# A change to a kernel

A Trainium2 kernel in Tile for eight cores. Each change is traced through the code before it is run; then its result is given, and at the end why.

## The inputs

From the reference program:

~~~python
D_MODEL = 1024
BATCH = 1
SEQ = 1024
DEPTH = 1
N_MIXERS = 2
N_META = 16
FOX_HEADS = 16
FOX_HEAD_DIM = D_MODEL // FOX_HEADS
FOX_Q_BLOCK = 128
HGRN_EXPAND = 128
HGRN_HEADS = D_MODEL // HGRN_EXPAND
HGRN_DK = HGRN_EXPAND
HGRN_DV = D_MODEL // HGRN_HEADS
HGRN_CHUNK = 64
FFN_HIDDEN = -(-8 * D_MODEL // (3 * 256)) * 256
N_FOX = (DEPTH + N_MIXERS - 1) // N_MIXERS
N_HGRN = DEPTH // N_MIXERS
EPS = 1e-6
kernel_name = "fox_hgrn2_interleaved_meta_trunk"
_drawn_inputs = setup_float32
def setup_float32(seed: int = 0) -> dict:
    key = jax.random.key(0)
    ks = jax.random.split(key, 18)
    D = D_MODEL
    nrm = lambda k, shape, fan: jax.random.normal(k, shape, jnp.float32) * fan ** -0.5
    gain = lambda k, shape: 1.0 + 0.02 * jax.random.normal(k, shape, jnp.float32)
    return {
        "x": jax.random.normal(ks[0], (BATCH, SEQ, D), jnp.float32),
        "meta_tokens": jax.random.normal(ks[1], (N_META, D), jnp.float32),
        "attn_norm": gain(ks[2], (DEPTH, D)),
        "ffn_norm": gain(ks[3], (DEPTH, D)),
        "final_norm": gain(ks[4], (D,)),
        "fox_w_in": nrm(ks[5], (N_FOX, D, 4 * D + FOX_HEADS), D),
        "fox_b_f": jax.random.uniform(ks[6], (N_FOX, FOX_HEADS), jnp.float32, 1.0, 4.0),
        "fox_q_norm": gain(ks[7], (N_FOX, FOX_HEAD_DIM)),
        "fox_k_norm": gain(ks[8], (N_FOX, FOX_HEAD_DIM)),
        "fox_w_out": nrm(ks[9], (N_FOX, D, D), D),
        "hgrn_w_in": nrm(ks[10], (N_HGRN, D, 4 * D), D),
        "hgrn_lower_bounds": 0.1 * jax.random.normal(ks[11], (DEPTH, D), jnp.float32),
        "hgrn_g_norm": gain(ks[12], (N_HGRN, HGRN_DV)),
        "hgrn_w_out": nrm(ks[13], (N_HGRN, D, D), D),
        "ffn_w_in": nrm(ks[14], (DEPTH, D, 2 * FFN_HIDDEN), D),
        "ffn_w_out": nrm(ks[15], (DEPTH, FFN_HIDDEN, D), FFN_HIDDEN),
    }
def setup_float32(seed=0):
    import zlib
    import numpy as np
    out = dict(_drawn_inputs(seed))
    spreads = {}
    factors = {'meta_tokens': 3.561,
     'attn_norm': 8.0,
     'ffn_norm': 4.117,
     'final_norm': 2.873,
     'fox_q_norm': 8.0,
     'fox_k_norm': 8.0}
    for name, (base, spread) in spreads.items():
        noise = np.random.default_rng([zlib.crc32(name.encode()), seed]).standard_normal(out[name].shape)
        drawn = base * np.exp(spread * noise) if base else spread * noise
        out[name] = __import__('jax').numpy.asarray(drawn.astype(out[name].dtype))
    for name, factor in factors.items():
        out[name] = (out[name] * factor).astype(out[name].dtype)
    return out
def setup_inputs():
    return {k: jnp.asarray(v).astype(jnp.bfloat16) for k, v in setup_float32(0).items()}
~~~

## The kernel

This version passes the check below. Lines that stand in the diff are not repeated here, as marked.

~~~python
import concourse.bass as bass
import concourse.tile as tile
from concourse import mybir
BF, F16, F32 = mybir.dt.bfloat16, mybir.dt.float16, mybir.dt.float32
ACT = mybir.ActivationFunctionType
ALU = mybir.AluOpType
AX = mybir.AxisListType
D = 1024
KT = 8
NT = 8
HID = 2816
HB = 22
EPS = 1e-6
NA = 69
CS = 16.0
def input_shard_spec():
    return {}
def kernel(tc, ins, outs):
    nc = tc.nc
    pid = nc.sync.partition_id()
    x = ins["x"][0]
    meta = ins["meta_tokens"]
    w_in = ins["fox_w_in"][0]
    out = outs[0][0]
    cpool = tc.sbuf_pool(name="const", bufs=1)
# ... lines 26 to 41 stand in the diff
        xm = cp.tile([16, D], BF, name="xm")
        nc.scalar.dma_start(out=xm[:], in_=meta[:, :])
        gqk = cp.tile([64, 2], BF, name="gqk")
# ... lines 45 to 50 stand in the diff
            nc.sync.dma_start(out=wraw[:, :, s * 128:(s + 1) * 128],
                              in_=w_src[:, :, s, bass.ds(pid * 128, 128)])
        load_x(nc.sync, 2, 2)
        nc.sync.dma_start(
            out=wraw[:, :, 512:514],
            in_=w_in[:, bass.ds(pid * 2 + 4 * D, 2)].rearrange("(kt p) n -> p kt n", p=128))
        bfb = cp.tile([128, 2], BF, name="bfb")
        nc.sync.dma_start(out=bfb[:], in_=ins["fox_b_f"][0:1, bass.ds(pid * 2, 2)].broadcast_to([128, 2]))
        load_x(nc.sync, 4, 2)
        load_x(nc.sync, 6, 2)
        wfi_src = ins["ffn_w_in"][0].rearrange("(kt p) n -> p kt n", p=128)
        wfo_src = ins["ffn_w_out"][0].rearrange("(b p) n -> p b n", p=128)
        wo_src = ins["fox_w_out"][0].rearrange("(kt p) n -> p kt n", p=128)
        wfi, wfo, wo = {}, [], []
# ... lines 65 to 84 stand in the diff
        xown = cp.tile([128, D], BF, name="xown")
        nc.sync.dma_start(out=xown[:], in_=x[bass.ds(pid * 128, 128), :])
        for b in range(4, HB, 4):
            load_wfi(b)
        gfin = cp.tile([128, D], BF, name="gfin")
        nc.sync.dma_start(out=gfin[:], in_=ins["final_norm"].rearrange("(o n) -> o n", o=1).broadcast_to([128, D]))
        for b in range(0, HB, 4):
            load_rows(wfo_src, wfo, b, min(HB, b + 4))
        ones_f = cp.tile([128, 128], F32, name="ones_f")
        nc.gpsimd.memset(ones_f[:], 1.0)
        ident = cp.tile([128, 128], F16, name="ident")
        identb = cp.tile([128, 128], BF, name="identb")
        for t in (ident, identb):
            nc.gpsimd.affine_select(out=t[:], in_=ones_f[:], pattern=[[-1, 128]], compare_op=ALU.is_equal,
                                    fill=0.0, base=0, channel_multiplier=1)
        upper = cp.tile([128, 128], F32, name="upper")
        nc.gpsimd.affine_select(out=upper[:], in_=ones_f[:], pattern=[[1, 128]], compare_op=ALU.is_ge,
                                fill=0.0, base=0, channel_multiplier=-1)
        zero_f = cp.tile([128, 128], F32, name="zero_f")
        nc.gpsimd.memset(zero_f[:], 0.0)
        mqk = cp.tile([128, 128], BF, name="mqk")
        nc.gpsimd.affine_select(out=mqk[:], in_=zero_f[:], pattern=[[-1, 128]], compare_op=ALU.is_ge,
                                fill=-1e30, base=0, channel_multiplier=1)
        mkq = cp.tile([128, 128], BF, name="mkq")
        nc.gpsimd.affine_select(out=mkq[:], in_=zero_f[:], pattern=[[1, 128]], compare_op=ALU.is_ge,
                                fill=-1e30, base=0, channel_multiplier=-1)
        expo = cp.tile([128, 4], F32, name="expo")
        nc.gpsimd.memset(expo[:], -0.5)
        def rstd(out_ap, ss_ap, n, cols):
            p = ss_ap.shape[0]
            tmp = wk.tile([128, 4], F32, name="rs_tmp", tag="rs_tmp", bufs=4)
            nc.gpsimd.tensor_scalar(out=tmp[0:p, 0:cols], in0=ss_ap, scalar1=1.0 / n, scalar2=EPS, op0=ALU.mult, op1=ALU.add)
            nc.gpsimd.tensor_tensor(out=out_ap, in0=tmp[0:p, 0:cols], in1=expo[0:p, 0:cols], op=ALU.pow)
        g1 = cp.tile([128, KT], F32, name="g1")
        g2b = cp.tile([128, KT], BF, name="g2b")
        fbuf = cp.tile([128, 9, 2], F32, name="fbuf")
        nc.vector.memset(fbuf[:, 0, :], 1e4)
        logf = cp.tile([128, 9, 2], F32, name="logf")
        cneg = cp.tile([128, 9, 2], F32, name="cneg")
        vaug = cp.tile([128, 9, 130], BF, name="vaug")
        nc.vector.memset(vaug[:, :, 64:65], 1.0)
        qk = cp.tile([128, 9, 4, 72], F16, name="qk")
        nc.gpsimd.memset(qk[:, :, 0:2, 64:66], 0.0)
        nc.gpsimd.memset(qk[:, :, 0:2, 66:69], CS)
        nc.gpsimd.memset(qk[:, :, 2:4, 64:66], CS)
        kgain = cp.tile([128, 1], F32, name="kgain")
# ... lines 131 to 144 stand in the diff
        sig = cp.tile([128, 8, 128], F32, name="sig")
        obuf = cp.tile([128, 8, 128], BF, name="obuf")
# ... lines 147 to 155 stand in the diff
            r = wk.tile([128, 3], F32, name="r", tag="r", bufs=6)
            rstd(r[0:p, 0:1], ss[0:p, :], D, 1)
            nc.gpsimd.tensor_scalar(out=r[0:p, 1:2], in0=ss[0:p, :], scalar1=EPS / D, scalar2=EPS * EPS, op0=ALU.mult, op1=ALU.add)
# ... lines 159 to 178 stand in the diff
            nc.vector.reduce_sum(s4[0:p, :], sq[0:p], axis=AX.X)
            r4 = wk.tile([128, 4], F32, name="r4", tag="r4", bufs=3)
# ... lines 181 to 197 stand in the diff
            nc.scalar.activation(out=la[:, 0:n, :], in_=z, func=ACT.Abs)
# ... lines 199 to 205 stand in the diff
            for s in range(1, i + 1):
                a = max(lo - s, 0)
                shifts.append((a + s, a, i + 1 - s - a))
            for j, (o0, a, m) in enumerate(shifts):
                nc.tensor.matmul(pcv[:, o0:o0 + m, :], lhsT=ones_f[:], rhs=logf[:, a:a + m, :], start=False, stop=(j == len(shifts) - 1))
            cn = cneg[:, lo:i + 1, :]
            nc.vector.tensor_scalar(out=cn, in0=pcv[:, lo:i + 1, :], scalar1=-1.0 / CS, scalar2=None, op0=ALU.mult)
            for lv in range(3):
                kc = qk[:, lo:i + 1, 2:4, 66 + lv]
# ... lines 215 to 309 stand in the diff
            for i4 in range(4):
                i = 4 * c + i4
# ... lines 312 to 358 stand in the diff
            inc = cc.remote_dma_broadcast_einops(orow[:], oT[:].rearrange("p (s t) -> p s t", s=8), remote_sem=recv, rearrange="R p S t -> S p R t")
# ... lines 360 to 370 stand in the diff
                jk = wk.tile([128, 512], BF, name="jk2", tag="jk2", bufs=1)
                nc.scalar.activation(out=jk[:], in_=src[:, a, :], func=ACT.Square, accum_out=ss2[:, a:a + 1])
            st = wk.tile([128, 1], F32, name="st", tag="st", bufs=2)
            nc.vector.tensor_tensor(out=st[:], in0=ss2[:, 0:1], in1=ss2[:, 1:2], op=ALU.add)
            rr = wk.tile([128, 1], F32, name="rr", tag="rr", bufs=2)
            rstd(rr[:], st[:], D, 1)
            return rr
# ... lines 378 to 384 stand in the diff
        nc.vector.tensor_tensor(out=hfT[:], in0=pt[:].rearrange("p (k t) -> p k t", t=128),
                                in1=g2b[:].unsqueeze(2).broadcast_to([128, KT, 128]), op=ALU.mult)
# ... lines 387 to 413 stand in the diff
~~~

## The check

Each version is built for the chip and then run in the instruction-level simulator with its race detector on. The run must end, and the outputs must be finite and agree with the reference within bounds. A version can fail by a data race, a semaphore race, a deadlock, NaN or inf, wrong values, a read of memory that it has not written, or a refusal by the build. The simulator fills memory that was never written with NaN and refuses most reads of bytes that still belong to an earlier tile. Tile gives a tile its slot at its first write; tiles of one tag take their slots in the order in which the code first writes them, while other ready work may be reordered; a deadlock over slots is found when the kernel is built.

## Change 1, to the kernel above

~~~diff
--- before.py
+++ after.py
@@ -26,16 +26,15 @@
     work = tc.sbuf_pool(name="work", bufs=2)
     pp = tc.psum_pool(name="psum", bufs=1)
     with cpool as cp, work as wk, pp as ps:
-        def big():
-            return ps.tile([128, 2, 512], F32, name="big", tag="big", bufs=3)
-        def small(dt=F32):
-            n = 512 if dt == F32 else 1024
-            return ps.tile([128, n], dt, name="small", tag="small", bufs=2)
-        xg = [cp.tile([128, 4, D], BF, name="w8", tag="w8", bufs=14) for _ in range(2)]
+        def bank(dt=F32):
+            return ps.tile([128, 512 if dt == F32 else 1024], dt, name="bk", tag="bk", bufs=6)
+        xg = [cp.tile([128, 4, D], BF, name="w8", tag="w8", bufs=16) for _ in range(2)]
         xt = [xg[i // 4][:, i % 4, :] for i in range(NT)]
         def load_x(eng, i, n):
             eng.dma_start(out=xg[i // 4][:, i % 4:i % 4 + n, :],
                           in_=x[i * 128:(i + n) * 128, :].rearrange("(j p) d -> p j d", p=128))
+        warm = cp.tile([1, 1], F32, name="warm")
+        nc.vector.memset(warm[:], 1.0)
         load_x(nc.scalar, 0, 2)
         g12 = cp.tile([16, 128], BF, name="g12")
         nc.scalar.dma_start(out=g12[0:8, :], in_=ins["attn_norm"][0].rearrange("(kt p) -> kt p", p=128))
@@ -45,6 +44,7 @@
         nc.gpsimd.dma_start(out=gqk[:, 0:1], in_=ins["fox_q_norm"][0].rearrange("(p o) -> p o", o=1))
         nc.gpsimd.dma_start(out=gqk[:, 1:2], in_=ins["fox_k_norm"][0].rearrange("(p o) -> p o", o=1))
         nc.gpsimd.dma_start(out=g12[8:16, :], in_=ins["ffn_norm"][0].rearrange("(kt p) -> kt p", p=128))
+        nc.scalar.activation(out=warm[:], in_=warm[:], func=ACT.Ln)
         wraw = cp.tile([128, KT, 514], BF, name="wraw", tag="wraw_act")
         w_src = w_in[:, 0:4 * D].rearrange("(kt p) (s c) -> p kt s c", p=128, s=4)
         for s in range(4):
@@ -65,20 +65,24 @@
         def load_wfi(b):
             if b < 20:
                 for a, o in enumerate((0, HID)):
-                    t = cp.tile([128, KT, 512], BF, name="w8", tag="w8", bufs=14)
+                    t = cp.tile([128, KT, 512], BF, name="w8", tag="w8", bufs=16)
                     nc.sync.dma_start(out=t[:], in_=wfi_src[:, :, o + b * 128:o + b * 128 + 512])
                     for j in range(4):
                         wfi[a, b + j] = (t, j * 128)
                 return
-            t = cp.tile([128, KT, 512], BF, name="w8", tag="w8", bufs=14)
+            t = cp.tile([128, KT, 512], BF, name="w8", tag="w8", bufs=16)
             for a, o in enumerate((0, HID)):
                 nc.sync.dma_start(out=t[:, :, a * 256:(a + 1) * 256], in_=wfi_src[:, :, o + 20 * 128:o + 22 * 128])
                 for j in range(2):
                     wfi[a, 20 + j] = (t, a * 256 + j * 128)
         def load_rows(src, lst, b, e):
-            t = cp.tile([128, 4, D], BF, name="w8", tag="w8", bufs=14)
+            t = cp.tile([128, 4, D], BF, name="w8", tag="w8", bufs=16)
             nc.sync.dma_start(out=t[:, 0:e - b, :], in_=src[:, b:e, :])
             lst.extend((t, j) for j in range(e - b))
+        hT = [cp.tile([128, 4, D], BF, name="w8", tag="w8", bufs=16) for _ in range(2)]
+        for t in hT:
+            nc.vector.memset(t[:, 0, 0:1], 0.0)
+        hTm = cp.tile([128, KT, 16], BF, name="hTm")
         load_wfi(0)
         load_rows(wo_src, wo, 0, 4)
         load_rows(wo_src, wo, 4, 8)
@@ -131,14 +135,12 @@
         nc.gpsimd.memset(kgain[:], 1.0)
         wg = cp.tile([128, KT, 514], F16, name="wg", tag="wg_hy")
         def gains(k0, dst):
-            pt = small(BF)
+            pt = bank(BF)
             nc.tensor.transpose(pt[:, 0:16], g12[:], identb[0:16, 0:16])
             nc.vector.tensor_copy(dst[:], pt[:, k0:k0 + 8])
-        def scale_w():
+        def scale_w(c0, c1):
             for kt in range(KT):
-                nc.vector.tensor_scalar(out=wg[:, kt, :], in0=wraw[:, kt, :], scalar1=g1[:, kt:kt + 1], scalar2=None, op0=ALU.mult)
-            nc.vector.scalar_tensor_tensor(out=kgain[0:64, :], in0=gqk[:, 0:1], scalar=0.125, in1=gqk[:, 1:2], op0=ALU.mult, op1=ALU.mult)
-        hT = cp.tile([128, KT, 1040], BF, name="hT", tag="hT_every")
+                nc.vector.tensor_scalar(out=wg[:, kt, c0:c1], in0=wraw[:, kt, c0:c1], scalar1=g1[:, kt:kt + 1], scalar2=None, op0=ALU.mult)
         qT = [cp.tile([NA, 1024], F16, name=f"qT{h}", tag=f"qT{h}") for h in range(2)]
         kT = [cp.tile([NA, 1024], F16, name=f"kT{h}", tag=f"kT{h}") for h in range(2)]
         kTm = cp.tile([NA, 2, 16], F16, name="kTm")
@@ -147,9 +149,13 @@
         oT = cp.tile([128, 1024], BF, name="oT")
         st_ = {}
         def tile_of(i):
-            return (xm, 16, 1024) if i == 0 else (xt[i - 1], 128, (i - 1) * 128)
+            return (xm, 16) if i == 0 else (xt[i - 1], 128)
+        def xT(i, kt, n=1):
+            if i == 0:
+                return hTm[:, kt:kt + n, :]
+            return hT[kt // 4][:, kt % 4:kt % 4 + n, (i - 1) * 128:i * 128]
         def a_stat(i):
-            xx, p, t0 = tile_of(i)
+            xx, p = tile_of(i)
             junk = wk.tile([128, D], BF, name="junk", tag="junk", bufs=1)
             ss = wk.tile([128, 1], F32, name="ss", tag="ss", bufs=4)
             nc.scalar.activation(out=junk[0:p, :], in_=xx[0:p, :], func=ACT.Square, accum_out=ss[0:p, :])
@@ -159,20 +165,19 @@
             nc.gpsimd.tensor_scalar(out=r[0:p, 2:3], in0=r[0:p, 0:1], scalar1=-1.0, scalar2=None, op0=ALU.mult)
             st_["r", i] = r
         def a_transpose(i):
-            xx, p, t0 = tile_of(i)
-            bv = small(BF)[:].rearrange("p (k t) -> p k t", t=128)
+            xx, p = tile_of(i)
+            bv = bank(BF)[:].rearrange("p (k t) -> p k t", t=128)
             for kt in range(KT):
                 nc.tensor.transpose(bv[:, kt, 0:p], xx[0:p, kt * 128:(kt + 1) * 128], identb[0:p, 0:p])
-            nc.vector.tensor_copy(hT[:, 0:4, t0:t0 + p], bv[:, 0:4, 0:p])
-            nc.scalar.copy(hT[:, 4:8, t0:t0 + p], bv[:, 4:8, 0:p])
-        def a_proj(i):
-            xx, p, t0 = tile_of(i)
+            nc.vector.tensor_copy(xT(i, 0, 4), bv[:, 0:4, 0:p])
+            nc.scalar.copy(xT(i, 4, 4), bv[:, 4:8, 0:p])
+        def a_projqk(i):
+            p = tile_of(i)[1]
             r = st_["r", i]
-            pj = big()
-            for a, (c0, c1) in enumerate(((0, 384), (384, 514))):
-                for kt in range(KT):
-                    nc.tensor.matmul(pj[0:p, a, 0:c1 - c0], lhsT=hT[:, kt, t0:t0 + p], rhs=wg[:, kt, c0:c1], start=(kt == 0), stop=(kt == KT - 1))
-            pj4 = pj[0:p, 0, 0:256].rearrange("p (a d) -> p a d", d=64)
+            pj = bank()
+            for kt in range(KT):
+                nc.tensor.matmul(pj[0:p, 0:256], lhsT=xT(i, kt), rhs=wg[:, kt, 0:256], start=(kt == 0), stop=(kt == KT - 1))
+            pj4 = pj[0:p, 0:256].rearrange("p (a d) -> p a d", d=64)
             sq = wk.tile([128, 4, 64], F32, name="sq", tag="sq", bufs=2)
             nc.scalar.activation(out=sq[0:p], in_=pj4, func=ACT.Square)
             s4 = wk.tile([128, 4], F32, name="s4", tag="s4", bufs=3)
@@ -181,17 +186,23 @@
             tmp = wk.tile([128, 4], F32, name="rs_tmp", tag="rs_tmp", bufs=4)
             nc.gpsimd.tensor_scalar(out=tmp[0:p, :], in0=s4[0:p, :], scalar1=1.0 / 64, scalar2=r[0:p, 1:2], op0=ALU.mult, op1=ALU.add)
             nc.gpsimd.tensor_tensor(out=r4[0:p, :], in0=tmp[0:p, :], in1=expo[0:p, :], op=ALU.pow)
+            st_["p", i] = (pj4, r4)
+        def a_projv(i):
+            p = tile_of(i)[1]
+            r = st_["r", i]
+            pj = bank()
+            for kt in range(KT):
+                nc.tensor.matmul(pj[0:p, 0:258], lhsT=xT(i, kt), rhs=wg[:, kt, 256:514], start=(kt == 0), stop=(kt == KT - 1))
             nc.vector.tensor_scalar(out=vaug[0:p, i, :].rearrange("p (h d) -> p h d", d=65)[:, :, 0:64],
-                                    in0=pj[0:p, 0, 256:384].rearrange("p (h d) -> p h d", d=64), scalar1=r[0:p, 0:1], scalar2=None, op0=ALU.mult)
-            nc.vector.scalar_tensor_tensor(out=fbuf[0:p, i, :], in0=pj[0:p, 1, 128:130], scalar=r[0:p, 0:1], in1=bfb[0:p, :], op0=ALU.mult, op1=ALU.add)
+                                    in0=pj[0:p, 0:128].rearrange("p (h d) -> p h d", d=64), scalar1=r[0:p, 0:1], scalar2=None, op0=ALU.mult)
+            nc.vector.scalar_tensor_tensor(out=fbuf[0:p, i, :], in0=pj[0:p, 256:258], scalar=r[0:p, 0:1], in1=bfb[0:p, :], op0=ALU.mult, op1=ALU.add)
             if i:
-                nc.scalar.activation(out=sig[:, i - 1, :], in_=pj[0:p, 1, 0:128], func=ACT.Exp, scale=r[0:p, 2:3])
-            st_["p", i] = (pj4, r4)
+                nc.scalar.activation(out=sig[:, i - 1, :], in_=pj[0:p, 128:256], func=ACT.Exp, scale=r[0:p, 2:3])
         def a_norm(i):
             p = tile_of(i)[1]
             pj4, r4 = st_["p", i]
             nc.vector.tensor_tensor(out=qk[0:p, i, :, 0:64], in0=pj4, in1=r4[0:p, :].unsqueeze(2).broadcast_to([p, 4, 64]), op=ALU.mult)
-        def a_cumsum(lo, i):
+        def a_logf(lo, i):
             n = i + 1 - lo
             z = fbuf[:, lo:i + 1, :]
             la = wk.tile([128, 5, 2], F32, name="la", tag="la", bufs=2)
@@ -199,7 +210,8 @@
             nc.scalar.activation(out=la[:, 0:n, :], in_=la[:, 0:n, :], func=ACT.Exp, scale=-1.0)
             nc.scalar.activation(out=la[:, 0:n, :], in_=la[:, 0:n, :], func=ACT.Ln, bias=1.0)
             nc.vector.scalar_tensor_tensor(out=logf[:, lo:i + 1, :], in0=z, scalar=0.0, in1=la[:, 0:n, :], op0=ALU.min, op1=ALU.subtract)
-            pc = small()
+        def a_cumsum(lo, i):
+            pc = bank()
             pcv = pc[:, 0:18].rearrange("p (a h) -> p a h", h=2)
             nc.tensor.matmul(pcv[:, lo:i + 1, :], lhsT=upper[:], rhs=logf[:, lo:i + 1, :], start=True, stop=False)
             shifts = []
@@ -215,95 +227,97 @@
                 nc.vector.tensor_copy(kc, cn)
                 if lv < 2:
                     nc.vector.tensor_tensor(out=cn, in0=cn, in1=kc, op=ALU.subtract)
-        def a_qkT(lo):
-            if lo == 0:
-                pt = small(F16)
-                for h in range(2):
-                    nc.tensor.transpose(pt[0:NA, h * 16:(h + 1) * 16], qk[0:16, 0, 2 + h, 0:NA], ident[0:16, 0:16])
-                nc.vector.tensor_scalar(out=kTm[:].rearrange("p h t -> p (h t)"), in0=pt[0:NA, 0:32], scalar1=kgain[0:NA, :], scalar2=None, op0=ALU.mult)
-            g0 = 0 if lo == 0 else 512
+        def a_kTm():
+            nc.vector.scalar_tensor_tensor(out=kgain[0:64, :], in0=gqk[:, 0:1], scalar=0.125, in1=gqk[:, 1:2], op0=ALU.mult, op1=ALU.mult)
+            pt = bank(F16)
             for h in range(2):
-                for side in (0, 1):
-                    pt = small(F16)
-                    for j in range(4):
-                        ti = 1 + g0 // 128 + j
-                        nc.tensor.transpose(pt[0:NA, j * 128:(j + 1) * 128], qk[:, ti, side * 2 + h, 0:NA], ident[:])
-                    if side:
-                        nc.vector.tensor_scalar(out=kT[h][:, g0:g0 + 512], in0=pt[0:NA, 0:512], scalar1=kgain[0:NA, :], scalar2=None, op0=ALU.mult)
-                    else:
-                        nc.scalar.copy(qT[h][:, g0:g0 + 512], pt[0:NA, 0:512])
+                nc.tensor.transpose(pt[0:NA, h * 16:(h + 1) * 16], qk[0:16, 0, 2 + h, 0:NA], ident[0:16, 0:16])
+            nc.vector.tensor_scalar(out=kTm[:].rearrange("p h t -> p (h t)"), in0=pt[0:NA, 0:32], scalar1=kgain[0:NA, :], scalar2=None, op0=ALU.mult)
+        def a_qT(g, h):
+            pt = bank(F16)
+            for j in range(4):
+                nc.tensor.transpose(pt[0:NA, j * 128:(j + 1) * 128], qk[:, 1 + 4 * g + j, h, 0:NA], ident[:])
+            nc.scalar.copy(qT[h][:, g * 512:g * 512 + 512], pt[0:NA, 0:512])
+        def a_kT(g, h):
+            pt = bank(F16)
+            for j in range(4):
+                nc.tensor.transpose(pt[0:NA, j * 128:(j + 1) * 128], qk[:, 1 + 4 * g + j, 2 + h, 0:NA], ident[:])
+            nc.vector.tensor_scalar(out=kT[h][:, g * 512:g * 512 + 512], in0=pt[0:NA, 0:512], scalar1=kgain[0:NA, :], scalar2=None, op0=ALU.mult)
         def gate(g):
             s = sig[:, 4 * g:4 * g + 4, :]
             nc.scalar.activation(out=s, in_=s, func=ACT.Ln, bias=1.0)
             nc.scalar.activation(out=s, in_=s, func=ACT.Exp, scale=-1.0)
         def p1(h, c):
-            mx = wk.tile([128, 4], F32, name="mx", tag="mx", bufs=2)
-            mxm = wk.tile([128, 4], F32, name="mxm", tag="mxm", bufs=2)
-            pm = small()
+            mx = wk.tile([128, 4, 4], F32, name="mx", tag="mx", bufs=2)
+            pm = bank()
             for j in range(4):
                 i = 4 * c + j
                 nc.tensor.matmul(pm[:, j * 16:(j + 1) * 16], lhsT=qT[h][:, i * 128:(i + 1) * 128], rhs=kTm[:, h, :], start=True, stop=True)
-            nc.vector.reduce_max(mxm[:], pm[:, 0:64].rearrange("p (j k) -> p j k", k=16), axis=AX.X)
+            nc.vector.reduce_max(mx[:, :, 0], pm[:, 0:64].rearrange("p (j k) -> p j k", k=16), axis=AX.X)
+            yield
             for j in range(4):
                 i = 4 * c + j
-                b = big()
-                bf_ = b[:].rearrange("p a n -> p (a n)")
                 n = (i + 1) * 128
                 lq = qT[h][:, i * 128:(i + 1) * 128]
                 for a in range(0, n, 512):
                     e = min(n, a + 512)
-                    nc.tensor.matmul(bf_[:, a:e], lhsT=lq, rhs=kT[h][:, a:e], start=True, stop=e != n)
-                nc.tensor.matmul(bf_[:, n - 128:n], lhsT=identb[:], rhs=mqk[:], start=False, stop=True)
-                nc.vector.reduce_max(mx[:, j:j + 1], bf_[:, 0:n], axis=AX.X)
-            nc.vector.tensor_tensor(out=mx[:], in0=mx[:], in1=mxm[:], op=ALU.max)
+                    b = bank()
+                    nc.tensor.matmul(b[:, 0:e - a], lhsT=lq, rhs=kT[h][:, a:e], start=True, stop=e != n)
+                    if e == n:
+                        nc.tensor.matmul(b[:, e - a - 128:e - a], lhsT=identb[:], rhs=mqk[:], start=False, stop=True)
+                    nc.vector.reduce_max(mx[:, j, 1 + a // 512:2 + a // 512], b[:, 0:e - a], axis=AX.X)
+                    yield
+            m = wk.tile([128, 4], F32, name="m", tag="m", bufs=2)
+            nc.vector.reduce_max(m[:], mx[:, :, 0:2 + c], axis=AX.X)
             nm = wk.tile([128, 4, 2], F16, name="nm", tag="nm", bufs=2)
-            nc.vector.tensor_scalar(out=nm[:, :, 0], in0=mx[:], scalar1=-1.0 / CS, scalar2=None, op0=ALU.mult)
-            nc.vector.scalar_tensor_tensor(out=nm[:, :, 1], in0=mx[:], scalar=-1.0 / CS, in1=nm[:, :, 0], op0=ALU.mult, op1=ALU.subtract)
-            pt = small(F16)
+            nc.vector.tensor_scalar(out=nm[:, :, 0], in0=m[:], scalar1=-1.0 / CS, scalar2=None, op0=ALU.mult)
+            nc.vector.scalar_tensor_tensor(out=nm[:, :, 1], in0=m[:], scalar=-1.0 / CS, in1=nm[:, :, 0], op0=ALU.mult, op1=ALU.subtract)
+            yield
+            pt = bank(F16)
             for j in range(4):
                 nc.tensor.transpose(pt[64:66, j * 128:(j + 1) * 128], nm[:, j, :], ident[:])
             nc.vector.tensor_copy(qT[h][64:66, c * 512:(c + 1) * 512], pt[64:66, 0:512])
         def p2(h, c):
             v0 = 64 * h
-            po = small()
+            po = ps.tile([128, 512], F32, name="po", tag="po", bufs=2)
             pov = po[:].rearrange("p (i n) -> p i n", n=128)
-            def pv(j, w, q0, off):
-                kp = w.shape[0]
-                for i4 in range(q0 // 128, 4):
-                    nc.tensor.matmul(pov[:, i4, 0:65], lhsT=w[:, off + i4 * 128 - q0:off + i4 * 128 - q0 + 128],
-                                     rhs=vaug[0:kp, j, v0:v0 + 65], start=(j == 0 and i4 == 0), stop=(j == 4 * c + 3 and i4 == 3))
-            b = big()
-            nc.tensor.matmul(b[0:16, 0, :], lhsT=kTm[:, h, :], rhs=qT[h][:, c * 512:(c + 1) * 512], start=True, stop=True)
+            qc = qT[h][:, c * 512:(c + 1) * 512]
+            n_left = [14 + 16 * c]
+            def pv(parts):
+                for (j, w, q0, off) in parts:
+                    kp = w.shape[0]
+                    for i4 in range(q0 // 128, 4):
+                        n_left[0] -= 1
+                        nc.tensor.matmul(pov[:, i4, 0:65], lhsT=w[:, off + i4 * 128 - q0:off + i4 * 128 - q0 + 128],
+                                         rhs=vaug[0:kp, j, v0:v0 + 65], start=(j == 0 and i4 == 0), stop=(n_left[0] == 0))
+            b = bank()
+            nc.tensor.matmul(b[0:16, :], lhsT=kTm[:, h, :], rhs=qc, start=True, stop=True)
             pTm = wk.tile([16, 512], BF, name="pTm", tag="pTm", bufs=2)
-            nc.scalar.activation(out=pTm[:], in_=b[0:16, 0, :], func=ACT.Exp)
+            nc.scalar.activation(out=pTm[:], in_=b[0:16, :], func=ACT.Exp)
             todo = [[(0, pTm, 0, 0)]]
-            groups = [(j, j + 1) for j in range(0, 4 * c, 2)] + [(4 * c, 4 * c + 3), (4 * c + 1, 4 * c + 2)]
-            for grp in groups:
-                b = big()
-                bfl = b[:].rearrange("p a n -> p (a n)")
+            yield
+            for grp in [(j,) for j in range(4 * c + 1)] + [(4 * c + 1, 4 * c + 3), (4 * c + 2,)]:
+                b = bank()
                 off, parts = 0, []
+                pT = wk.tile([128, 512], BF, name="pT", tag="pT", bufs=6)
                 for j in grp:
                     q0 = max(0, 128 * j - 512 * c)
                     n = 512 - q0
                     diag_ = j >= 4 * c
-                    if off // 512 != (off + n - 1) // 512:
-                        off = 512
-                    nc.tensor.matmul(bfl[:, off:off + n], lhsT=kT[h][:, j * 128:(j + 1) * 128], rhs=qT[h][:, c * 512 + q0:(c + 1) * 512], start=True, stop=not diag_)
+                    nc.tensor.matmul(b[:, off:off + n], lhsT=kT[h][:, j * 128:(j + 1) * 128], rhs=qc[:, q0:512], start=True, stop=not diag_)
                     if diag_:
-                        nc.tensor.matmul(bfl[:, off:off + 128], lhsT=identb[:], rhs=mkq[:], start=False, stop=True)
-                    parts.append((j, q0, off, n))
+                        nc.tensor.matmul(b[:, off:off + 128], lhsT=identb[:], rhs=mkq[:], start=False, stop=True)
+                    parts.append((j + 1, pT, q0, off))
                     off += n
-                pT = wk.tile([128, 1024], BF, name="pT", tag="pT", bufs=3)
-                if parts[1][2] == parts[0][2] + parts[0][3]:
-                    nc.scalar.activation(out=pT[:, 0:off], in_=bfl[:, 0:off], func=ACT.Exp)
-                else:
-                    for (_, _, o_, n_) in parts:
-                        nc.scalar.activation(out=pT[:, o_:o_ + n_], in_=bfl[:, o_:o_ + n_], func=ACT.Exp)
-                for t in todo.pop():
-                    pv(*t)
-                todo.append([(j + 1, pT, q0, o_) for (j, q0, o_, n_) in parts])
-            for t in todo.pop():
-                pv(*t)
+                nc.scalar.activation(out=pT[:, 0:off], in_=b[:, 0:off], func=ACT.Exp)
+                todo.append(parts)
+                if len(todo) > 2:
+                    pv(todo.pop(0))
+                yield
+            for t in todo:
+                pv(t)
+                yield
+            assert n_left[0] == 0
             dcol, d0 = (64, 0) if h == 0 else (0, 1)
             rd = wk.tile([128, 4], F32, name="rd", tag="rd", bufs=2)
             nc.vector.reciprocal(rd[:], pov[:, :, dcol])
@@ -312,47 +326,72 @@
                 nc.vector.scalar_tensor_tensor(out=obuf[:, i, 64 * h:64 * h + 64], in0=pov[:, i4, d0:d0 + 64], scalar=rd[:, i4:i4 + 1],
                                                in1=sig[:, i, 64 * h:64 * h + 64], op0=ALU.mult, op1=ALU.mult)
         def o_transpose(c):
-            pt = small(BF)
+            pt = bank(BF)
             for i4 in range(4):
                 nc.tensor.transpose(pt[:, i4 * 128:(i4 + 1) * 128], obuf[:, 4 * c + i4, :], identb[:])
             nc.vector.tensor_copy(oT[:, c * 512:(c + 1) * 512], pt[:, 0:512])
+        def run(*gens):
+            gens = list(gens)
+            while gens:
+                for g in list(gens):
+                    if next(g, StopIteration) is StopIteration:
+                        gens.remove(g)
+        def seq(*gens):
+            for g in gens:
+                if callable(g):
+                    g()
+                    yield
+                else:
+                    yield from g
         with tc.manual_schedule(engines={mybir.EngineType.PE, mybir.EngineType.DVE, mybir.EngineType.Activation, mybir.EngineType.Pool}):
             a_stat(1)
             gains(0, g1)
             a_transpose(1)
+            a_stat(0)
+            a_transpose(2)
             a_stat(2)
-            a_transpose(2)
-            a_stat(0)
             a_transpose(0)
-            scale_w()
+            scale_w(0, 256)
+            a_projqk(0)
+            a_projqk(1)
+            scale_w(256, 514)
+            a_transpose(3)
             for i in range(9):
-                if i >= 1 and i + 2 < 9:
+                if 1 <= i and i + 2 < 9:
                     a_stat(i + 2)
-                if i >= 2 and i + 1 < 9:
-                    a_transpose(i + 1)
-                a_proj(i)
+                if 1 <= i and i + 3 < 9:
+                    a_transpose(i + 3)
+                if i >= 2:
+                    a_projqk(i)
+                a_projv(i)
                 if i >= 1:
                     a_norm(i - 1)
+                if i == 4:
+                    a_logf(0, 4)
                 if i == 5:
                     a_cumsum(0, 4)
                 if i == 6:
-                    a_qkT(0)
+                    a_kTm()
+                    a_kT(0, 0)
+                    a_qT(0, 0)
                     gate(0)
+                if i == 7:
+                    run(p1(0, 0))
+                    a_kT(0, 1)
+                    a_qT(0, 1)
             a_norm(8)
-            a_cumsum(5, 8)
+            a_logf(5, 8)
+            run(p1(1, 0), seq(lambda: a_qT(1, 0), lambda: a_qT(1, 1)))
+            gate(1)
+            run(p2(0, 0), seq(lambda: a_cumsum(5, 8)))
+            a_kT(1, 0)
+            a_kT(1, 1)
+            run(p2(1, 0), p1(0, 1))
+            o_transpose(0)
+            run(p2(0, 1), p1(1, 1))
+            run(p2(1, 1))
+            o_transpose(1)
             gains(8, g2b)
-        p1(0, 0)
-        a_qkT(5)
-        gate(1)
-        p1(1, 0)
-        p1(0, 1)
-        p2(0, 0)
-        p1(1, 1)
-        p2(1, 0)
-        o_transpose(0)
-        p2(0, 1)
-        p2(1, 1)
-        o_transpose(1)
         orow = cp.tile([128, 8, 128], BF, name="orow")
         with tc.collective(replica_groups=[list(range(8))], shared_outs=[orow[:]], sems=1) as cc:
             (recv,) = cc.sems
@@ -360,11 +399,11 @@
             cc.wait_inc(recv, inc, acquire=[orow[:]])
         hy = cp.tile([128, 2, 2, 512], F32, name="hy", tag="wg_hy")
         h1, y = hy[:, 0], hy[:, 1]
-        b = big()
         for a in range(2):
+            b = bank()
             for kt in range(KT):
-                nc.tensor.matmul(b[:, a, :], lhsT=orow[:, kt, :], rhs=wo[kt][0][:, wo[kt][1], a * 512:(a + 1) * 512], start=(kt == 0), stop=(kt == KT - 1))
-            nc.vector.tensor_tensor(out=h1[:, a, :], in0=b[:, a, :], in1=xown[:, a * 512:(a + 1) * 512], op=ALU.add)
+                nc.tensor.matmul(b[:], lhsT=orow[:, kt, :], rhs=wo[kt][0][:, wo[kt][1], a * 512:(a + 1) * 512], start=(kt == 0), stop=(kt == KT - 1))
+            nc.vector.tensor_tensor(out=h1[:, a, :], in0=b[:], in1=xown[:, a * 512:(a + 1) * 512], op=ALU.add)
         def row_rstd(src):
             ss2 = wk.tile([128, 2], F32, name="ss2", tag="ss2", bufs=2)
             for a in range(2):
@@ -378,7 +417,7 @@
         rr = row_rstd(h1)
         hf = cp.tile([128, 1024], F16, name="hf", tag="qT0")
         nc.vector.tensor_scalar(out=hf[:], in0=h1.rearrange("p a n -> p (a n)"), scalar1=rr[:], scalar2=None, op0=ALU.mult)
-        pt = small(F16)
+        pt = bank(F16)
         for kt in range(KT):
             nc.tensor.transpose(pt[:, kt * 128:(kt + 1) * 128], hf[:, kt * 128:(kt + 1) * 128], ident[:])
         hfT = cp.tile([128, KT, 128], F16, name="hfT", tag="qT1")
@@ -387,27 +426,29 @@
         act = cp.tile([128, HB, 128], BF, name="act", tag="wraw_act")
         for b0 in range(0, HB, 4):
             n = min(4, HB - b0)
-            b = big()
+            b = (bank(), bank())
             for j in range(n):
                 for a, o in enumerate((0, HID)):
                     wt, w0 = wfi[a, b0 + j]
                     for kt in range(KT):
-                        nc.tensor.matmul(b[:, a, j * 128:(j + 1) * 128], lhsT=wt[:, kt, w0:w0 + 128], rhs=hfT[:, kt, :], start=(kt == 0), stop=(kt == KT - 1))
+                        nc.tensor.matmul(b[a][:, j * 128:(j + 1) * 128], lhsT=wt[:, kt, w0:w0 + 128], rhs=hfT[:, kt, :], start=(kt == 0), stop=(kt == KT - 1))
             sg = wk.tile([128, 512], F32, name="sg", tag="sg", bufs=2)
-            nc.scalar.activation(out=sg[:, 0:n * 128], in_=b[:, 0, 0:n * 128], func=ACT.Silu)
-            nc.vector.tensor_tensor(out=act[:, b0:b0 + n, :], in0=b[:, 1, 0:n * 128].rearrange("p (j t) -> p j t", t=128),
+            nc.scalar.activation(out=sg[:, 0:n * 128], in_=b[0][:, 0:n * 128], func=ACT.Silu)
+            nc.vector.tensor_tensor(out=act[:, b0:b0 + n, :], in0=b[1][:, 0:n * 128].rearrange("p (j t) -> p j t", t=128),
                                     in1=sg[:, 0:n * 128].rearrange("p (j t) -> p j t", t=128), op=ALU.mult)
-        b = big()
         for a in range(2):
+            b = bank()
             for k_ in range(HB):
-                nc.tensor.matmul(b[:, a, :], lhsT=act[:, k_, :], rhs=wfo[k_][0][:, wfo[k_][1], a * 512:(a + 1) * 512], start=(k_ == 0), stop=(k_ == HB - 1))
-            nc.vector.tensor_tensor(out=y[:, a, :], in0=b[:, a, :], in1=h1[:, a, :], op=ALU.add)
+                nc.tensor.matmul(b[:], lhsT=act[:, k_, :], rhs=wfo[k_][0][:, wfo[k_][1], a * 512:(a + 1) * 512], start=(k_ == 0), stop=(k_ == HB - 1))
+            nc.vector.tensor_tensor(out=y[:, a, :], in0=b[:], in1=h1[:, a, :], op=ALU.add)
         rr = row_rstd(y)
         yo = cp.tile([128, 1024], BF, name="yo", tag="kT0")
         nc.vector.scalar_tensor_tensor(out=yo[:], in0=y.rearrange("p a n -> p (a n)"), scalar=rr[:], in1=gfin[:], op0=ALU.mult, op1=ALU.mult)
-        every = cp.tile([128, 8, 1024], BF, name="every", tag="hT_every")
-        with tc.collective(replica_groups=[list(range(8))], shared_outs=[every[:]], sems=1) as cc:
-            (recv,) = cc.sems
-            inc = cc.remote_dma_broadcast_einops(every[:], yo[:], remote_sem=recv, repeat="R p f -> S p R f")
-            cc.wait_inc(recv, inc, acquire=[every[:]])
-        nc.sync.dma_start(out=out.rearrange("(r p) f -> p r f", p=128), in_=every[:])
+        every = [cp.tile([128, 8, 512], BF, name="w8", tag="w8", bufs=16) for _ in range(2)]
+        with tc.collective(replica_groups=[list(range(8))], shared_outs=[e[:] for e in every], sems=2) as cc:
+            for a in range(2):
+                inc = cc.remote_dma_broadcast_einops(every[a][:], yo[:, a * 512:(a + 1) * 512], remote_sem=cc.sems[a], repeat="R p f -> S p R f")
+            for a in range(2):
+                cc.wait_inc(cc.sems[a], inc, acquire=[every[a][:]])
+        for a in range(2):
+            nc.sync.dma_start(out=out.rearrange("(r p) f -> p r f", p=128)[:, :, a * 512:(a + 1) * 512], in_=every[a][:])
~~~

### Trace

1. The diff in order.
 - PSUM: `big` (2 banks, bufs=3) and `small` (bufs=2) become `bank`, tag `bk`, bufs=6; p2 adds tag `po`, bufs=2.
 - `w8` goes from 14 to 16 slots; hT becomes two `w8` tiles plus `hTm`; `every` becomes two `w8` tiles; tag `hT_every` is gone.
 - `warm` is new: a memset and an Ln.
 - `scale_w(c0, c1)` is split, and the kgain product moves to `a_kTm`.
 - `a_proj` splits into `a_projqk`/`a_projv`, and `a_cumsum` into `a_logf`/`a_cumsum`.
 - `a_qkT` splits into `a_kTm`, `a_qT`, `a_kT`.
 - p1 and p2 become generators, and all attention now lies inside `manual_schedule`.
 - FFN and output projections use single banks; the last collective uses two semaphores.

2. PSUM space. `bk` has 6 slots of 2 KiB (512 F32 or 1024 two-byte elements) and `po` has 2. The sum is 8 banks, the whole of PSUM as the Trainium skill gives it. It fits.

3. SBUF. Two more `w8` slots add 2 × 4·1024·2 = 16384 bytes and `hTm` adds 256. Removing `hT_every` frees max(8·1040·2, 8·1024·2) = 16640. These cancel exactly. `pT` was 3 × 2048 and is now 6 × 1024, equal. `warm`, `mx`, `m` less `mxm` come to about a hundred bytes. Growth is negligible.

4. `w8` order. First writes: xg0, xg1 (the second by `load_x(nc.sync, 4, 2)`), hT0, hT1 by `nc.vector.memset(t[:, 0, 0:1], 0.0)`, wfi(0) 2, wo 2, wfi(4..16) 8, wfi(20) 1, wfo 6, every 2. The first 16 tiles take fresh slots. Tile 17, wfi(20), needs xg0 back; wfo0 to wfo2 can take xg1, hT0, hT1; wfo3 to wfo5 need wo or early wfi tiles. Can a blocked sync DMA hold back something its release needs? wraw, bfb, xg, wo, xown and gfin are all issued on sync before wfi(20). Only wfo loads and the final stores follow. The FFN up-projection needs wfi only, so it frees slots before wfo3 to wfo5 are consumed. No cycle.

5. Is all of hT written before use? `xT(i, 0, 4)` is hT0[:, 0:4, (i-1)*128:i*128] and `xT(i, 4, 4)` is hT1 over the same tokens. For i=1 that is 0:128, i=5 512:640, i=8 896:1024. For i=0 both halves of `hTm` get 16 columns. `a_transpose` runs for 1, 2, 0, 3, then 4 at trip 1 up to 8 at trip 5; projqk(2) comes at trip 2 and projqk(8) at trip 8. Each read follows its write. `lhsT=xT(i, kt)` has a unit middle dim, [128,1,128]: still one partition dim and at most 128 free columns, which the engine's access patterns can carry.

6. Weight columns. `scale_w(0, 256)` precedes projqk(0), which reads 0:256. `scale_w(256, 514)` precedes projv(0), which reads 256:514, locally v 0:128, gate 128:256, f 256:258, matching the slices read. kgain's product now precedes its first reader, the kTm scaling.

7. Slots in strict code order. A projqk bank is held until `a_norm`. Trip 1 has pq0 and pq1 live beside t4 and pv1, whose readers follow at once: four. At trip 2, t5, pq2, pv2 come with pq1 live, since norm(0) was issued at trip 1. Would strict rotation be a problem? Slots come from a free pool, so a held pq1 blocks only itself. `r4` (bufs=3): at trip 2 r4(2) joins 0 (released) and 1. `r` (bufs=6) is live from stat(i) to projv(i), at most about four. Closed.

8. Order of q/k data. kT(0,·) at trips 6 and 7 needs norms 1 to 4 (norm(4) at trip 5) and cumsum(0,4), also trip 5. That cumsum reads logf from `a_logf(0, 4)` at trip 4, after projv(4). `a_qT(1, ·)` runs before cumsum(5,8): does it read what is not there? The q side has columns 64:66 zero and 66:69 CS from memsets; the cumsum writes only `qk[:, lo:i + 1, 2:4, 66 + lv]`. It needs just norms 5 to 8, all issued. cumsum(5,8) runs beside p2(0,0), before both `a_kT(1, ·)`.

9. The shift rows. p1(0,0) writes qT[0][64:66, 0:512] after a_qT(0,0). a_qT(0,1) precedes p1(1,0); a_qT(1,h) precedes p1(h,1). Interleaved pairs p2(1,0)/p1(0,1) and p2(0,1)/p1(1,1) touch different heads. Each p2(h,c) starts after p1(h,c) has ended.

10. p1 columns. Column 0 comes from the meta reduce. For c=0, n = 128..512, one trip, column 1; the read is 0:2. For c=1, n = 640..1024, a = 0 and 512, columns 1 and 2; the read is 0:3. Column 3 is never read. At i=4 the second block is 128 wide and the mask lands at `e - a - 128` = 0; at i=7 it lands at 384. No unwritten byte.

11. p2 accumulation. Matmuls into `pov` for c=0: meta 4, j=0 4, pair (1,3) 3+1, (2,) 2, which is 14. For c=1: 4 + 5·4 + 4 + 2 = 30 = 14 + 16. The assertion holds. The meta group is popped first, so `start` falls on its i4=0 alone; the Trainium skill says this clears the bank's bits, so the other three column blocks overwrite first and then add. In pair (5,7): 384 columns at 0, then 128 at 384. The second `start` clears bits of a group already finished, not its data, and its mask adds at 384:512, where the bit has just been set. `todo` keeps at most three pT live, under 6.

12. `run` and `seq`: the generators yield None, so `next(g, StopIteration)` gives StopIteration only at exhaustion; lambdas are callable, generators are not. p1's tail after its last yield still runs, so the qT copy is issued. gate(0) needs projv(1..4), done by trip 4; gate(1) follows projv(8), and both precede their p2.

13. FFN: `b[a]` starts each 128-column group at its own j; earlier groups in that bank are complete, so clearing bits is harmless. Output projections finish each half `a` in a bank of its own.

14. Last collective. Two transfers use `cc.sems[0]` and `cc.sems[1]`, each with its own wait. `inc` is reused from a=1; both transfers are the same `repeat=` broadcast, so the count matches. Could peers write `every` while weights in those slots are still read here? Both tiles are in `shared_outs`, the collective's handle on readiness, as `hT_every` was when it reused hT. Each store reads a half acquired by its wait.

15. `warm`: memset to 1.0, Ln in place gives 0, finite and legal on ScalarE.

16. No fault was found. The riskiest new accesses are the remote writes into reused `w8` slots, closed by `shared_outs=[e[:] for e in every]` with one semaphore each, and the three-dimensional `lhsT`, which is well-formed by shape. The forecast is a pass, with some doubt left over builder checks.

Verdict before the run: it passes the check (chance of passing: 82 in 100).

### Result

The version passed the check.

## Why change 1 passed

A near version deadlocked:

~~~text
concourse.bass_interp.DeadlockException: Deadlock detected!
Tile w8_166 (needed by I-167, InstDMACopy from kernel.py::80) is waiting for a slot of tag 'w8' (without tag= or offset=, a tile's tag is its name) of pool 'const' (bufs=16); all of that tag's slots are held by w8_105, w8_106, w8_133, w8_135, w8_137, w8_139, w8_143, w8_145, w8_147, w8_149, w8_151, w8_153, w8_155, w8_157, w8_159, w8_164.
If the tiles on a line above must be live at the same time, raise bufs= for their tag or give some of them another tag.
Core 0, ins I-169, InstDMACopy from kernel.py::80 deadlocked waiting for instruction I-167, InstDMACopy from kernel.py::80 to start in instruction I-169
[cut]
~~~

From that version to this one:

~~~diff
--- before.py
+++ after.py
@@ -81,4 +81,6 @@
             lst.extend((t, j) for j in range(e - b))
         hT = [cp.tile([128, 4, D], BF, name="w8", tag="w8", bufs=16) for _ in range(2)]
+        for t in hT:
+            nc.vector.memset(t[:, 0, 0:1], 0.0)
         hTm = cp.tile([128, KT, 16], BF, name="hTm")
         load_wfi(0)
~~~

The risky place is tag `w8`, where hT now shares 16 slots with x and the prefetched weights. The rule stated under The check decides it: a tile takes its slot at its first write, and tiles of one tag are first written in code order.

Here `nc.vector.memset(t[:, 0, 0:1], 0.0)` stands before `load_wfi(0)`. The order is x 2, hT 2, wfi(0) 2, wo 2, wfi(4) to wfi(16) 8, which fills 16. Tile 17, wfi(20), waits for an x tile. The transposes read x into PSUM and their copies write hT tiles that already hold slots, so x is released.

Without the memset, hT is first written by the copies in `a_transpose`, after every weight load in the code. The message's 16 holders fit x 2, wfi(0) 2, wo 2, wfi(4) to wfi(16) 8, wfi(20) 1 and the first wfo tile 1. `w8_166` is next in that order, the second wfo tile; the hunk above puts `lst.extend` at line 81, so `kernel.py::80` is the DMA of `load_rows`. It needs x to leave, x needs its transposes, and their copies need hT slots that come after the remaining wfo tiles. No hT tile holds a slot, so the cycle closes, and I-169 waits for I-167 to start.

Before the change hT shared tag `hT_every` only with the final `every`, which kept it out of this queue. Tile finds the near version's deadlock while building, so it gives no program for a chip.

The trace in hindsight. The forecast was right. Step 4 decided it: it quoted the memset as the first write of hT0 and hT1, counted 16 fresh slots and let wfi(20) wait for xg0.

Step 4 is false where it puts "gfin" among DMAs "issued on sync before wfi(20)" and says "Only wfo loads and the final stores follow". `load_wfi(b)` runs for b = 4, 8, 12, 16, 20 before gfin's DMA, so gfin follows wfi(20). Nothing before the final scaling reads gfin, so the conclusion stands. The same sentence of step 4 is also false in putting all of xg on sync: `load_x(nc.scalar, 0, 2)` loads the first half of xg0 on scalar, which does not change the order of first writes.

Step 14's closing of peer writes through `shared_outs` rested on a guess about the collective's handshake. That guess and step 16's doubt over builder checks are settled for the simulator by the pass; no run on a chip is shown.

To carry over. When a tile is moved into a slot tag shared with prefetched loads, list the tag's tiles by first write, and check that the tile which lets earlier holders be released gets its slot before the loads that wait for those holders.
